# A change to a kernel

A Trainium2 kernel in raw Bass. Each change is traced through the code before it is run; then its result is given, and at the end why.

## The inputs

From the reference program:

~~~python
D_MODEL = 1024
BATCH = 1
SEQ = 1024
DEPTH = 1
EPS = 1e-6
D_CONV = D_MODEL // 2
CONV_K = 3
HEAD_DIM = 64
N_HEADS = (D_MODEL // 2) // HEAD_DIM
N_KV_HEADS = 2
GQA_GROUP = N_HEADS // N_KV_HEADS
D_ATTN = N_HEADS * HEAD_DIM
D_KV = N_KV_HEADS * HEAD_DIM
WINDOW = 128
BLK = 128
D_MIX = D_CONV + D_ATTN
D_IN_PROJ = 3 * D_CONV + D_ATTN + 2 * D_KV
N_EXPERTS = 64
TOP_K = 8
N_GROUPS = 8
TOPK_GROUPS = 4
D_EXPERT = D_MODEL // 4
ROUTED_SCALE = 2.5
MOE_BLK = 128
kernel_name = "hymba_conv_swa_sink_alibi_moe_block"
_drawn_inputs = setup_inputs
def setup_inputs(seed: int = 0) -> dict:
    key = jax.random.key(seed)
    ks = jax.random.split(key, 20)
    f32 = jnp.float32
    nrm = lambda k, shape, scale: jax.random.normal(k, shape, f32) * scale
    gain = lambda k, shape: 1.0 + 0.02 * jax.random.normal(k, shape, f32)
    L = DEPTH
    return {
        "x": jax.random.normal(ks[0], (BATCH, SEQ, D_MODEL), f32),
        "mix_norm_w": gain(ks[1], (L, D_MODEL)),
        "w_in": nrm(ks[2], (L, D_MODEL, D_IN_PROJ), D_MODEL ** -0.5),
        "conv_w": nrm(ks[3], (L, CONV_K, D_CONV), CONV_K ** -0.5),
        "q_norm_w": gain(ks[4], (L, HEAD_DIM)),
        "k_norm_w": gain(ks[5], (L, HEAD_DIM)),
        "sinks": nrm(ks[6], (L, N_HEADS), 0.5),
        "conv_out_norm_w": gain(ks[7], (L, D_CONV)),
        "attn_out_norm_w": gain(ks[8], (L, D_ATTN)),
        "w_out": nrm(ks[9], (L, D_MIX, D_MODEL), D_MIX ** -0.5),
        "ffn_norm_w": gain(ks[10], (L, D_MODEL)),
        "w_router": nrm(ks[11], (L, D_MODEL, N_EXPERTS), D_MODEL ** -0.5),
        "router_bias": nrm(ks[12], (L, N_EXPERTS), 0.01),
        "w_exp_gate": nrm(ks[13], (L, N_EXPERTS, D_MODEL, D_EXPERT), D_MODEL ** -0.5),
        "w_exp_up": nrm(ks[14], (L, N_EXPERTS, D_MODEL, D_EXPERT), D_MODEL ** -0.5),
        "w_exp_down": nrm(ks[15], (L, N_EXPERTS, D_EXPERT, D_MODEL), D_EXPERT ** -0.5),
        "w_sh_gate": nrm(ks[16], (L, D_MODEL, D_EXPERT), D_MODEL ** -0.5),
        "w_sh_up": nrm(ks[17], (L, D_MODEL, D_EXPERT), D_MODEL ** -0.5),
        "w_sh_down": nrm(ks[18], (L, D_EXPERT, D_MODEL), D_EXPERT ** -0.5),
    }
def setup_inputs(seed=0):
    import zlib
    import numpy as np
    out = dict(_drawn_inputs(seed))
    spreads = {}
    factors = {}
    for name, (base, spread) in spreads.items():
        noise = np.random.default_rng([zlib.crc32(name.encode()), seed]).standard_normal(out[name].shape)
        drawn = base * np.exp(spread * noise) if base else spread * noise
        out[name] = __import__('jax').numpy.asarray(drawn.astype(out[name].dtype))
    for name, factor in factors.items():
        out[name] = (out[name] * factor).astype(out[name].dtype)
    return out
~~~

## The kernel

This version passes the check below. Parts that the changes do not touch are left out, as marked.

~~~python
from contextlib import ExitStack
import concourse.bass as bass
from concourse import mybir
F32 = mybir.dt.float32
BF16 = mybir.dt.bfloat16
I32 = mybir.dt.int32
ALU = mybir.AluOpType
ACT = mybir.ActivationFunctionType
AX = mybir.AxisListType
P = 128
EPS = 1e-6
BIG = 1e30
SCALE_ROUTED = 2.5
class Tile:
    def __init__(self, t):
        self.t, self.par, self.buf, self.use = t, t % 2, (t + 1) % 3, t // 3 + 1
        self.rows = slice(t * P, (t + 1) * P)
def hymba_moe(nc, x, mix_norm_w, w_in, conv_w, q_norm_w, k_norm_w, sinks, conv_out_norm_w, attn_out_norm_w,
              w_out, ffn_norm_w, w_router, router_bias, w_exp_gate, w_exp_up, w_exp_down, w_sh_gate, w_sh_up,
              w_sh_down, out):
    S, D = x.shape[1], x.shape[2]
    DC = conv_w.shape[2]
    HD = q_norm_w.shape[1]
    NH = sinks.shape[1]
    DA = NH * HD
    DIN = w_in.shape[2]
    DKV = (DIN - 3 * DC - DA) // 2
    NKV = DKV // HD
    HP = NH // NKV
    NE = w_router.shape[2]
    FE = w_exp_gate.shape[3]
    NG, TOPG, TOPK = 8, 4, 8
    EG = NE // NG
    NT = S // P
    KT = D // P
    FT = FE // P
    assert NT == 8 and KT == 8 and NKV == 2 and DC == DA == 512 and FT == 2
    HB = P // 2
    JMAX = S * TOPK // P + NE // 2
    JT = JMAX + 6
    MIN_JOBS = S * TOPK // P
    ROW = S + HB
    NSLOT = 4
    NSH = NT - 3
    NLATE = NT - NSH
    MERGES = (NSH + 1) // 2
    LATE_SLOT = (NE + 1) % NSLOT
    LATE_LOADS = (NE - NSLOT) // NSLOT + 2
    SLOTW = 3 * KT * FE
    x2, out2 = x[0], out[0]
    mixw_d, convw_d = mix_norm_w[0], conv_w[0]
    with ExitStack() as ctx:
        def sb(name, shape, dt=F32):
            return ctx.enter_context(nc.sbuf_tensor(name, shape, dt))
        def sem(name):
            return ctx.enter_context(nc.semaphore(name))
        u_dram = nc.dram_tensor("u_dram", [S + 2, DC], F32).ap()
        xn_dram = nc.dram_tensor("xn_dram", [S, D], F32).ap()
        xnT_dram = nc.dram_tensor("xnT_dram", [S, D], F32).ap()
        x1_dram = nc.dram_tensor("x1_dram", [S, D], F32).ap()
        table = nc.dram_tensor("slot_table", [NE * ROW, 2], F32).ap()
        psP = ctx.enter_context(nc.psum_tensor("psP", [P, 2, 512], F32))
        psT = ctx.enter_context(nc.psum_tensor("psT", [P, 8, 128], F32))
        psW = ctx.enter_context(nc.psum_tensor("psW", [P, 4, 512], F32))
        WIN = KT * DIN
        wts = sb("wts", [P, WIN + KT * D])
        w_in_sb = wts[:, 0:WIN].rearrange("p (k n) -> p k n", k=KT)
        w_out_sb = wts[:, WIN:WIN + KT * D].rearrange("p (k n) -> p k n", k=KT)
        assert WIN == 3 * SLOTW and KT * D >= SLOTW
        ident = sb("ident", [P, P])
# ... lines 71 to 88 left out
        AREA = 14 * 1024
        area = sb("area", [P, AREA])
        at = [0]
        def cut(words):
            at[0] += words
            assert at[0] <= AREA
            return area[:, at[0] - words:at[0]]
        x_sb = cut(3 * D).rearrange("p (b n) -> p b n", b=3)
        s_sb = cut(NH * 2 * P).rearrange("p (h k) -> p h k", h=NH)
# ... lines 98 to 149 left out
        GUW = KT * FE
# ... lines 151 to 153 left out
        gu1, gu0 = (cut(2 * GUW).rearrange("p (m n) -> p m n", m=2) for _ in range(2))
        hT = [cut(FE).rearrange("p (f n) -> p f n", f=FT) for _ in range(2)]
        base = cut(2 * NE)
        tab_i = cut(JT).bitcast(I32)
        tab_w = cut(JT)
        tabB_i = cut(JT)[0:HB, :].bitcast(I32)
        gu_b = [gu0.rearrange("p m (k f) -> p m k f", k=KT), gu1.rearrange("p m (k f) -> p m k f", k=KT)]
        dn_b = wts[:, NSLOT * SLOTW:NSLOT * SLOTW + FT * D]
        sg, hh = dsq[:, 0:FE], dsq[:, FE:2 * FE]
        xT = [bias[:, b * (NH // 2):(b + 1) * (NH // 2), :].rearrange("p h (a n) -> p (h a) n", n=P) for b in range(2)]
        xT_shared = [uT] + [area[:, o:o + D].rearrange("p (k n) -> p k n", k=KT) for o in (gates_at, gates_at + 2 * DC)] + \
            [xT[0], xT[1]] + [w.rearrange("p (k n) -> p k n", k=KT) for w in
                              (area[:, 2 * D:3 * D], convw[:, :, :].rearrange("p a n -> p (a n)")[:, 0:D], ffnw[:, :])]
        ab = area[:, 5 * D:5 * D + 2 * NLATE * D].rearrange("p (t c n) -> p t c n", t=NLATE, c=2)
        cnt_i = sb("cnt_i", [NE, 2], I32)
        nb_row = sb("nb_row", [NE, P], BF16)
# ... lines 170 to 244 left out
        s_th = sem("th")
        s_hT_ready = sem("hT_ready")
        s_down = sem("down")
        s_y_ready = sem("y_ready")
        s_xT_ready = sem("xT_ready")
        s_idx_cp = sem("idx_cp")
        s_added = [sem("added_out"), sem("added_x1")]
        s_merged = sem("merged")
        s_zero_st = sem("zero_st")
        s_ab = sem("ab_added")
        s_late = sem("late_ready")
        s_late_st = sem("late_st")
        ab_ld = [sem(f"ab_ld{t}") for t in range(NLATE)]
        s_jobs_ld = sem("jobs_ld")
        s_gu_copy = sem("gu_copy")
        s_dn_copy = sem("dn_copy")
        s_x_sq = sem("x_sq")
        x_ld = [sem(f"x_ld{b}") for b in range(3)]
        g_ld = [sem(f"g_ld{b}") for b in range(2)]
        r_ld = [sem(f"xT_ld{b}") for b in range(NT)]
        sh_st = [sem(f"sh_st{b}") for b in range(2)]
        win_ld = [sem(f"win_ld_{g}") for g in ("c", "h", "b", "q", "kv")]
        gu_ld = [sem(f"gu_ld{b}") for b in range(NSLOT)]
        dn_ld = [sem(f"dn_ld{b}") for b in range(NSLOT)]
        carried = {e.engine: sem(f"carried_{n}") for n, e in
                   (("sp", nc.sync), ("pool", nc.gpsimd), ("dve", nc.vector))}
        N_CONST = 11
        GROUPS = [("c", DC, DC), ("h", 2 * DC, DC), ("b", 0, DC), ("q", 3 * DC, DA), ("kv", 3 * DC + DA, 2 * DKV)]
        NGR = len(GROUPS)
        N_RT = NG + 17
        N_SL = 5
        CD = 15
        tiles = [Tile(t) for t in range(NT)]
        def front(step):
            for T in tiles[:-1]:
                N = tiles[T.t + 1]
                NN = tiles[T.t + 2] if T.t + 2 < NT else None
                step(T, N, NN, tiles[T.t - 1] if T.t else None)
        TB, TL = tiles[-2:]
        def side(j):
            return (NSH - j) % 2
        def k_bank(T):
            return 1 - side(0) if T.t == NT - 1 else (NGR * T.t + NGR - 1) % 2
        def shared_place(j):
            return xT_shared[j], r_ld[j]
        def pair_counts(eng, c):
            return (eng.value_load(n_jobs[0:1, 2 + c:3 + c], min_val=MIN_JOBS // 2 - c, max_val=JMAX // 2),
                    eng.value_load(n_jobs[0:1, 4 + c:5 + c], min_val=MIN_JOBS // 4 - c, max_val=JMAX // 4))
        def routed_jobs(eng, c, jobs, counts=None):
            pairs, full = counts or pair_counts(eng, c)
            with eng.Fori(0, full) as i:
                jobs(i * 2, (0, 1))
                jobs(i * 2 + 1, (0, 1))
            two = eng.alloc_register(f"two_{c}")
            eng.reg_load(two, n_jobs[0:1, 6 + c:7 + c])
            with eng.If_ne(two, 0):
                jobs(full * 2, (0, 1))
            one = eng.alloc_register(f"one_{c}")
            eng.reg_load(one, n_jobs[0:1, 8 + c:9 + c])
            with eng.If_ne(one, 0):
                jobs(pairs, (0,))
            return one
        def carry(eng):
            eng.sem_inc(carried[eng.engine], 1)
        def bc(ap, shape):
            return ap.to_broadcast(shape)
        block = ctx.enter_context(nc.Block())
        @block.sync
        def _(sp):
            def load_x(T):
                sp.dma_start(x_sb[:, T.buf], x2[T.rows, :]).then_inc(x_ld[T.buf], 16)
            load_x(tiles[0])
            for g, (_, c0, n) in enumerate(GROUPS):
                sp.dma_start(w_in_sb[:, :, c0:c0 + n], w_in[0].rearrange("(k p) n -> p k n", p=P)[:, :, c0:c0 + n]) \
                  .then_inc(win_ld[g], 16)
                if g == 2:
                    sp.wait_ge(s_const_pool, 15)
            load_x(tiles[1])
            sp.dma_start(w_out_sb, w_out[0].rearrange("(k p) n -> p k n", p=P)).then_inc(s_wout_ld, 16)
            load_x(tiles[2])
            sp.wait_ge(s_const_dve, 6)
            width = NE * ROW // (4 * P)
            sp.dma_start(table.rearrange("(p q j) c -> p q (j c)", p=P, q=4),
                         bc(tabT[:, 0:width, :].rearrange("p j c -> p (j c)").unsqueeze(1), [P, 4, 2 * width])) \
              .then_inc(s_init_st, 16)
            sp.dma_start(u_dram[0:2, :], zrow[:, :]).then_inc(s_init_st, 16)
            sp.wait_ge(s_init_st, 32)
            def shift_u(T):
                sp.wait_ge(s_u_ready, T.t + 1)
                sp.dma_start(u_dram[T.t * P + 2:(T.t + 1) * P + 2, :], u_sb).then_inc(s_u_st, 16)
                sp.wait_ge(s_u_st, (T.t + 1) * 16)
                if T.t:
                    sp.wait_ge(s_conv, T.t * 6)
                sp.dma_start(u1, u_dram[T.t * P + 1:(T.t + 1) * P + 1, :]).then_inc(s_u_ld, 16)
                sp.dma_start(u2, u_dram[T.t * P:(T.t + 1) * P, :]).then_inc(s_u_ld, 16)
            def store_xnT(T):
                sp.wait_ge(s_xnT_ready, T.t + 1)
                sp.dma_start(xnT_dram[T.rows, :], xnT.rearrange("p k n -> p (k n)")).then_inc(s_xnT_st, 16)
# ... lines 343 to 358 left out
            def load_gu(slot, gate, up):
                w = wts[:, slot * SLOTW:slot * SLOTW + 2 * GUW]
                sp.dma_start(w[:, 0:GUW], gate.rearrange("(p k) f -> p (k f)", k=KT)).then_inc(gu_ld[slot], 16)
                sp.dma_start(w[:, GUW:2 * GUW], up.rearrange("(p k) f -> p (k f)", k=KT)).then_inc(gu_ld[slot], 16)
            def load_dn(slot, down):
                w = wts[:, slot * SLOTW + 2 * GUW:(slot + 1) * SLOTW]
                sp.dma_start(w, down.rearrange("(p k) f -> p (k f)", k=FT)).then_inc(dn_ld[slot], 16)
            def load_w(slot, gate, up, down):
                load_gu(slot, gate, up)
                load_dn(slot, down)
            def shared_xT(j):
                buf, ld = shared_place(j)
                sp.dma_start(buf.rearrange("p k n -> p (k n)"), xnT_dram[j * P:(j + 1) * P, :]).then_inc(ld, 16)
            def shared_out(j):
                sp.wait_ge(s_y_ready, j + 1)
                sp.dma_start(out2[j * P:(j + 1) * P, :], ysb[:, side(j)]).then_inc(sh_st[side(j)], 16)
            sp.wait_ge(s_xnT_st, 16 * (NT - 2))
# ... lines 376 to 388 left out
            sp.wait_ge(s_xnT_st, 16 * (NT - 1))
            shared_xT(6)
            sp.wait_ge(s_x1_ready, NT)
            load_w(3, w_exp_gate[0, 2], w_exp_up[0, 2], w_exp_down[0, 2])
            sp.wait_ge(x1_st[TL.par], (TL.t // 2 + 1) * 16)
            sp.wait_ge(s_xn_ready, 3 * NT)
            shared_xT(5)
            store_xnT(TL)
            shared_out(0)
            shared_out(1)
            shared_out(2)
            sp.wait_ge(s_sc_tab, 16 * NT * 8)
            sp.wait_ge(s_xnT_st, 16 * NT)
            sp.wait_ge(s_xn_ready, 3 * NT)
            shared_xT(7)
            for j in range(3, NSH - 1):
                shared_out(j)
            def expert(w, e):
                return w[0, bass.ds(e, 1)].rearrange("a k f -> (a k) f")
            sp.wait_ge(s_down, NSH)
            load_w(0, w_exp_gate[0, 3], w_exp_up[0, 3], w_exp_down[0, 3])
            shared_out(NSH - 1)
            sp.wait_ge(s_n_jobs, 4)
            with sp.Fori(0, (NE - NSLOT) // NSLOT) as i:
                for k in range(NSLOT):
                    e = i * NSLOT + NSLOT + k
                    slot = (k + 1) % NSLOT
                    ended_at = sp.value_load(jend_i[0:1, bass.ds(e - NSLOT, 1)], min_val=0, max_val=JMAX)
                    sp.wait_ge(s_gu, ended_at + NSH)
                    load_gu(slot, expert(w_exp_gate, e), expert(w_exp_up, e))
                    sp.wait_ge(s_down, ended_at + NSH)
                    load_dn(slot, expert(w_exp_down, e))
            ended_at = sp.value_load(jend_i[0:1, NE - NSLOT:NE - NSLOT + 1], min_val=0, max_val=JMAX)
            sp.wait_ge(s_gu, ended_at + NSH)
            load_gu(LATE_SLOT, w_sh_gate[0], w_sh_up[0])
            sp.wait_ge(s_down, ended_at + NSH)
            load_dn(LATE_SLOT, w_sh_down[0])
            n = sp.value_load(n_jobs[0:1, 0:1], min_val=MIN_JOBS, max_val=JMAX)
            for b in range(2):
                sp.wait_ge(s_added[b], n * 16)
            carry(sp)
            sp.wait_ge(s_gu_copy, n + 2)
            for t in range(NLATE):
                r = slice((NSH + t) * P, (NSH + t + 1) * P)
                sp.dma_start(ab[:, t, 0], out2[r, :]).then_inc(ab_ld[t], 16)
                sp.dma_start(ab[:, t, 1], x1_dram[r, :]).then_inc(ab_ld[t], 16)
            for t in range(NLATE):
                sp.wait_ge(s_late, t + 1)
                sp.dma_start(out2[(NSH + t) * P:(NSH + t + 1) * P, :], ab[:, t, 1]).then_inc(s_late_st, 16)
            sp.wait_ge(s_merged, 16 * MERGES)
            sp.wait_ge(s_late_st, 16 * NLATE)
            carry(sp)
        @block.gpsimd
        def _(pool):
            def const(dst, src):
                pool.dma_start(dst, src, allow_slow_non_contiguous=True).then_inc(s_const_ld, 16)
            pool.dma_start(mixw[:, :], mix_norm_w[0].rearrange("(k p) -> p k", p=P),
                           allow_slow_non_contiguous=True).then_inc(s_mixw_ld, 16)
            nc.gpsimd.memset(minus_half[:, :], -0.5).then_inc(s_const_pool, 1)
            nc.gpsimd.memset(ident[:, :], 0.0).then_inc(s_const_pool, 1)
            pool.wait_ge(s_const_pool, 2)
            nc.gpsimd.affine_select(out=ident[:, :], in_=ident[:, :], compare_op=ALU.not_equal, fill=1.0, base=0,
                                    pattern=[[-1, P]], channel_multiplier=1).then_inc(s_const_pool, 1)
            def rsqrt(out_, in_, n, sem_, before):
                pool.wait_ge(sem_, before)
                nc.gpsimd.tensor_tensor(out_, in_, minus_half[:, 0:n], ALU.pow).then_inc(sem_, 1)
            def rsqrt_x(T):
                rsqrt(st_x[:, 2:3], st_x[:, 1:2], 1, s_x_rms, T.t * 2 + 1)
            rsqrt_x(tiles[0])
            const(outw[:, 0:KT // 2], conv_out_norm_w[0].rearrange("(k p) -> p k", p=P))
            const(outw[:, KT // 2:KT], attn_out_norm_w[0].rearrange("(k p) -> p k", p=P))
            for h in range(NKV):
                const(qw[h * HD:(h + 1) * HD, :], q_norm_w[0].rearrange("(p a) -> p a", a=1))
                const(kw[h * HD:(h + 1) * HD, :], k_norm_w[0].rearrange("(p a) -> p a", a=1))
            const(sink[:, :], sinks[0].partition_broadcast(P))
            const(convw[:, :, :].rearrange("p k n -> p (k n)"), conv_w[0].rearrange("k n -> (k n)").partition_broadcast(P))
            const(ffnw[:, :], ffn_norm_w[0].partition_broadcast(P))
            const(rbias[:, :], router_bias[0].partition_broadcast(P))
            const(wr[:, :, :].rearrange("p k n -> p (k n)"), w_router[0].rearrange("(p k) n -> p (k n)", k=KT))
            nc.gpsimd.memset(ones_bf[:, :], 1.0).then_inc(s_const_pool, 1)
            nc.gpsimd.memset(tri_bf[:, :], 1.0).then_inc(s_const_pool, 1)
            nc.gpsimd.memset(upper_bf[:, :], 1.0).then_inc(s_const_pool, 1)
            nc.gpsimd.memset(gtri[:, :, :], 1.0).then_inc(s_const_pool, 1)
            pool.wait_ge(s_const_pool, 7)
            nc.gpsimd.affine_select(out=tri_bf[:, :], in_=tri_bf[:, :], compare_op=ALU.is_gt, fill=0.0, base=0,
                                    pattern=[[1, P]], channel_multiplier=-1).then_inc(s_const_pool, 1)
            nc.gpsimd.affine_select(out=upper_bf[:, 0:NE], in_=upper_bf[:, 0:NE], compare_op=ALU.is_gt, fill=0.0,
# ... lines 476 to 487 left out
            def store(T):
                pool.wait_ge(s_xn_ready, (T.t + 1) * 3)
                pool.dma_start(xn_dram[T.rows, :], xn).then_inc(s_xn_st, 16)
                pool.dma_start(x1_dram[T.rows, :], x_sb[:, T.buf]).then_inc(x1_st[T.par], 16)
            def rsqrt_qk(T):
                rsqrt(st_q[:, 2, :], st_q[:, 1, :], NH + NKV, s_qk_norm, T.t * 8 + 5)
            def rsqrt_yc(T):
                rsqrt(st_y[:, 2, 0:1], st_y[:, 1, 0:1], 1, s_yc_rms, T.t * 2 + 1)
            def rsqrt_ya(T):
                rsqrt(st_y[:, 2, 1:2], st_y[:, 1, 1:2], 1, s_ya_rms, T.t * 2 + 1)
            def rsqrt_xn(T):
                rsqrt(st_n[:, 2:3], st_n[:, 1:2], 1, s_xn_ready, T.t * 3 + 1)
            def scatter_slots(t):
                if t == 0:
                    pool.wait_ge(s_init_st, 32)
                pool.wait_ge(s_slots, N_SL * (t + 1))
                for j in range(8):
                    n = t * 8 + j
                    pool.indirect_dma_start(out=table[:, :],
                                            out_offset=bass.IndirectOffsetOnAxis(ap=slot_i[:, n:n + 1], axis=0),
                                            in_=pay[:, t, j, :], in_offset=None).then_inc(s_sc_tab, 16)
# ... lines 509 to 540 left out
            def gather(j, par, copies):
                pool.wait_ge(s_xg_t, j - (NSH + 1))
                nc.gpsimd.tensor_copy(gidx[:, par:par + 1], tab_i[:, bass.ds(j - NSH, 1)]).then_inc(s_idx_cp, 1)
                pool.wait_ge(s_idx_cp, copies + 1)
                carry(pool)
                pool.indirect_dma_start(out=xg[:, par], out_offset=None, in_=xn_dram[:, :],
                                        in_offset=bass.IndirectOffsetOnAxis(ap=gidx[:, par:par + 1], axis=0),
                                        bounds_check=S - 1, oob_is_err=False).then_inc(g_ld[par], 16)
            def first_gather(r):
                if r >= 2:
                    pool.wait_ge(s_xg_t, r - 1)
                pool.indirect_dma_start(out=xg[:, r % 2], out_offset=None, in_=xn_dram[:, :],
                                        in_offset=bass.IndirectOffsetOnAxis(ap=tab_i[:, r:r + 1], axis=0),
                                        bounds_check=S - 1, oob_is_err=False).then_inc(g_ld[r % 2], 16)
            def scatter(j, par, copies):
                nc.gpsimd.tensor_copy(sidx[0][:, par:par + 1], tab_i[0:HB, bass.ds(j - NSH, 1)]).then_inc(s_idx_cp, 1)
                nc.gpsimd.tensor_copy(sidx[1][:, par:par + 1], tabB_i[:, bass.ds(j - NSH, 1)]).then_inc(s_idx_cp, 1)
                pool.wait_ge(s_idx_cp, copies + 2)
                pool.wait_ge(s_y_ready, j + 1)
                for b in range(2):
                    pool.wait_ge(sh_st[b], 16 * ((NSH + b) // 2))
                for b in range(2):
                    r = slice(b * HB, (b + 1) * HB)
                    pool.wait_ge(s_added[b], (j - NSH) * 16)
                    carry(pool)
                    pool.indirect_dma_start(out=(out2, x1_dram)[b][:, :],
                                            out_offset=bass.IndirectOffsetOnAxis(ap=sidx[b][:, par:par + 1], axis=0),
                                            in_=ysb[r, par], in_offset=None, bounds_check=S - 1,
                                            oob_is_err=False, compute_op=ALU.add).then_inc(s_added[b], 16)
            pool.wait_ge(x1_st[0], 8 * NT)
            pool.wait_ge(x1_st[1], 8 * NT)
            pool.wait_ge(s_zero_st, 16)
            pool.wait_ge(s_tab, 1)
            for r in range(4):
                first_gather(r)
            pool.wait_ge(s_tab, 3)
            pool.wait_ge(s_n_jobs, 4)
            n = pool.value_load(n_jobs[0:1, 0:1], min_val=MIN_JOBS, max_val=JMAX)
            def jobs(i, ks):
                for k in ks:
                    j = i * 2 + (NSH + k)
                    gather(j + 4, k, i * 6 + 3 * k)
                    scatter(j, k, i * 6 + (1 + 3 * k))
            routed_jobs(pool, 0, jobs)
            pool.wait_ge(g_ld[0], ((n + 5) // 2) * 16)
            pool.wait_ge(g_ld[1], ((n + 4) // 2) * 16)
            for b in range(2):
                pool.wait_ge(s_added[b], n * 16)
            carry(pool)
            for a in range(MERGES):
                r = slice(2 * a * P, min(2 * a + 2, NSH) * P)
                pool.dma_start(out2[r, :].rearrange("(p r) n -> p (r n)", r=2),
                               x1_dram[r, :].rearrange("(p r) n -> p (r n)", r=2),
                               accum_op=ALU.add, max_dma_last_dim=8192).then_inc(s_merged, 16)
        @block.tensor
        def _(pe):
            def mm(out_, lhsT, rhs, start, stop):
                return nc.tensor.matmul(out_, lhsT, rhs, start=start, stop=stop)
            def t_x(T):
                pe.wait_ge(x_ld[T.buf], T.use * 16)
                if T.t == 1:
                    pe.wait_ge(s_uT_ready, 1)
                for k in range(KT):
                    i = nc.tensor.transpose(psT[:, k, :], x_sb[:, T.buf, k * P:(k + 1) * P], ident[:, :])
                i.then_inc(s_tx, 1)
            def project(T, g, ks=range(KT)):
                _, c0, n = GROUPS[g]
                bank = (NGR * T.t + g) % 2
                if 0 in ks:
                    if g == 0:
                        pe.wait_ge(s_uT_ready, T.t + 1)
                    if T.t or g >= 2:
                        pe.wait_ge(s_proj_out, T.t * NGR + (g - 1))
                for k in ks:
                    i = mm(psP[:, bank, 0:n], uT[:, k, :], w_in_sb[:, k, c0:c0 + n], k == 0, k == KT - 1)
                if KT - 1 in ks:
                    i.then_inc(s_proj, 1)
            def t_qk(T):
                pe.wait_ge(s_qk_norm, (T.t + 1) * 8)
                for hp in range(HP):
                    nc.tensor.transpose(psW[:, 0, hp * P:(hp + 1) * P], qn[:, hp * P:(hp + 1) * P], ident[:, :])
                nc.tensor.transpose(psP[:, k_bank(T), 2 * P:3 * P], kn[:, :], ident[:, :]).then_inc(s_tqk, 1)
            def scores(T):
                pe.wait_ge(s_qkT, (T.t + 1) * 2)
                if T.t:
                    pe.wait_ge(s_x1_ready, T.t)
                if T.t >= 2:
                    pe.wait_ge(s_pos_ready, T.t - 1)
                for hp in range(HP):
                    for half in range(0 if T.t else 1, 2):
                        for kv in range(NKV):
                            r = slice(kv * HD, (kv + 1) * HD)
                            h = kv * HP + hp
                            o = psW[:, h // 2, ((h % 2) * 2 + half) * P:((h % 2) * 2 + half + 1) * P]
                            i = mm(o, qT[r, hp, :], kT[r, T.par if half else 1 - T.par, :], True, True)
                i.then_inc(s_scores, 1)
            def t_p(T, first, part=None):
                pe.wait_ge(s_exps, (T.t + 1) * 9 if part is None else T.t * 9 + (part + 1) * HP)
                for h in range(NH) if part is None else range(part * HP, (part + 1) * HP):
                    for half in range(1 if first else 0, 2):
                        n = h * 2 + half
                        i = nc.tensor.transpose(psW[:, n // 4, (n % 4) * P:(n % 4 + 1) * P],
                                                s_sb[:, h, half * P:(half + 1) * P], ident[:, :])
                i.then_inc(s_pt_half if part == 0 else s_pt, 1)
            def p_v(T, first, part=None):
                if part == 0:
                    pe.wait_ge(s_pT_half, 1)
                else:
                    pe.wait_ge(s_pT_ready, T.t + 1)
                for h in range(NH) if part is None else range(part * HP, (part + 1) * HP):
                    v = slice(DKV + (h // HP) * HD, DKV + (h // HP + 1) * HD)
                    o = psW[:, 0, h * HD:(h + 1) * HD]
                    if not first:
                        mm(o, pT[:, 2 * h, :], kv_sb[:, 1 - T.par, v], True, False)
                    i = mm(o, pT[:, 2 * h + 1, :], kv_sb[:, T.par, v], first, True)
                if part != 0:
                    i.then_inc(s_pv, 1)
            def t_y(T):
                pe.wait_ge(s_yc_scaled, T.t + 1)
                pe.wait_ge(s_ya_scaled, T.t + 1)
                if T.t:
                    pe.wait_ge(s_xnT_ready, T.t)
                else:
                    pe.wait_ge(s_uT_ready, 2)
                for k in range(KT):
                    i = nc.tensor.transpose(psT[:, k, :], ys[:, k * P:(k + 1) * P], ident[:, :])
                i.then_inc(s_ty, 1)
            def out_project(T, n):
                if n == 0:
                    pe.wait_ge(s_yT_ready, T.t + 1)
                for k in range(KT):
                    i = mm(psW[:, 2 + n, :], yT[:, k, :], w_out_sb[:, k, n * 512:(n + 1) * 512], k == 0, k == KT - 1)
                if n == 1:
                    i.then_inc(s_outproj, 1)
            def t_xn(T):
                pe.wait_ge(s_xn_ready, (T.t + 1) * 3)
                for k in range(KT):
                    i = nc.tensor.transpose(psT[:, k, :], xn[:, k * P:(k + 1) * P], ident[:, :])
                i.then_inc(s_txn, 1)
            def router(T):
                pe.wait_ge(s_xnT_ready, T.t + 1)
                for k in range(KT):
                    i = mm(psW[:, 1, 0:NE], xnT[:, k, :], wr[:, k, :], k == 0, k == KT - 1)
                i.then_inc(s_logits, 1)
            def position(T):
                pe.wait_ge(s_route, (T.t + 1) * N_RT)
                mm(psW[:, 1, 0:NE], ones_bf[:, :], msum[:, T.t, :], True, False)
                mm(psW[:, 1, 0:NE], tri_bf[:, :], m_all[:, T.t, :], False, False)
                mm(psW[:, 1, 0:NE], ones_bf[:, :], eo_bf[:, :], False, True).then_inc(s_position, 1)
            def step(T, N, NN, B):
                first = B is None
                if N:
                    project(N, 0, range(0, 6 if first else KT))
                if first:
                    t_qk(T)
# ... lines 696 to 716 left out
                if N:
                    project(N, 3, range(5 if first else 3, KT))
                    project(N, 4, range(0, 4))
                t_y(T)
                if N:
                    project(N, 4, range(4, KT))
                if first:
                    pe.wait_ge(s_wout_ld, 16)
                out_project(T, 0)
                if N:
                    t_qk(N)
                if B:
                    position(B)
                if NN:
                    t_x(NN)
                out_project(T, 1)
            def t_job(j, par, nth):
                pe.wait_ge(g_ld[par], nth * 16)
                if not (isinstance(j, int) and j == NSH):
                    pe.wait_ge(s_xT_ready, j - NSH)
                for k in range(KT):
                    i = nc.tensor.transpose(psT[:, k, :], xg[:, par, k * P:(k + 1) * P], ident[:, :])
                i.then_inc(s_xg_t, 1)
            def gate_up_late(t, ks):
                buf, ld = shared_place(NSH + t)
                if 0 in ks:
                    pe.wait_ge(ld, 16)
                    pe.wait_ge(gu_ld[LATE_SLOT], 32 * LATE_LOADS)
                    if t >= 2:
                        pe.wait_ge(s_hT_ready, n + (NSH + t - 1))
                w = wts[:, LATE_SLOT * SLOTW:LATE_SLOT * SLOTW + 2 * GUW].rearrange("p (m k f) -> p m k f", m=2, k=KT)
                for k in ks:
                    i = mm(psP[:, t % 2, :].rearrange("p (m f) -> p m f", m=2), buf[:, k, :], w[:, :, k, :], k == 0,
                           k == KT - 1)
                if KT - 1 in ks:
                    i.then_inc(s_gu, 1)
            def t_h_late(j, t):
                pe.wait_ge(s_h_ready, j + (t + 1))
                for f in range(FT):
                    i = nc.tensor.transpose(psP[:, t % 2, f * P:(f + 1) * P], hh[:, f * P:(f + 1) * P], ident[:, :])
                i.then_inc(s_th, 1)
            def down_late(j, t):
                pe.wait_ge(s_hT_ready, j + (t + 1))
                pe.wait_ge(dn_ld[LATE_SLOT], 16 * LATE_LOADS)
                if t == 0:
                    pe.wait_ge(s_y_ready, j)
                else:
                    pe.wait_ge(s_late, t)
                for n in range(2):
                    for f in range(FT):
                        o = LATE_SLOT * SLOTW + 2 * GUW + f * D + n * 512
                        i = mm(psW[:, 2 + n, :], hT[(t + 1) % 2][:, f, :], wts[:, o:o + 512], f == 0, f == FT - 1)
                i.then_inc(s_down, 1)
            def gate_up(j, ks=range(KT)):
                buf, ld = shared_place(j)
                if 0 in ks:
                    pe.wait_ge(ld, 16)
                    if j >= 2:
                        pe.wait_ge(s_hT_ready, j - 1)
                w = wts[:, 0:2 * GUW].rearrange("p (m k f) -> p m k f", m=2, k=KT)
                for k in ks:
                    i = mm(psP[:, side(j), :].rearrange("p (m f) -> p m f", m=2), buf[:, k, :], w[:, :, k, :], k == 0,
                           k == KT - 1)
                if KT - 1 in ks:
                    i.then_inc(s_gu, 1)
            def gate_up_halves(j, par, w0):
                pe.wait_ge(s_xT_ready, j - (NSH - 1))
                pe.wait_ge(s_hT_ready, j - 1)
                pe.wait_ge(s_gu_copy, j - (NSH - 1))
                w = wts[:, bass.ds(w0, 2 * GUW)].rearrange("p (m k f) -> p m k f", m=2, k=KT)
                for k in range(KT):
                    mm(psP[0:HB, par, :].rearrange("p (m f) -> p m f", m=2), xT[par][:, k, 0:HB], w[:, :, k, :], k == 0,
                       k == KT - 1)
                    i = mm(psP[HB:P, par, :].rearrange("p (m f) -> p m f", m=2), xT[par][:, k, HB:P], gu_b[par][:, :, k, :],
                           k == 0, k == KT - 1)
                i.then_inc(s_gu, 1)
            def t_h(j, to):
                pe.wait_ge(s_h_ready, j + 1)
                for f in range(FT):
                    i = nc.tensor.transpose(to[:, f * P:(f + 1) * P], hh[:, f * P:(f + 1) * P], ident[:, :])
                i.then_inc(s_th, 1)
            def down(j, ns=(0, 1)):
                if 0 in ns:
                    pe.wait_ge(s_hT_ready, j + 1)
                    pe.wait_ge(dn_ld[0], 16)
                    if j >= 1:
                        pe.wait_ge(s_y_ready, j)
                for n in ns:
                    for f in range(FT):
                        o = 2 * GUW + f * D + n * 512
                        i = mm(psW[:, 2 + n, :], hT[1 - side(j)][:, f, :], wts[:, o:o + 512], f == 0, f == FT - 1)
                if 1 in ns:
                    i.then_inc(s_down, 1)
            def down_halves(j, w0):
                pe.wait_ge(s_hT_ready, j + 1)
                pe.wait_ge(s_y_ready, j)
                pe.wait_ge(s_dn_copy, j - (NSH - 2))
                for n in range(2):
                    for f in range(FT):
                        o = f * D + n * 512
                        mm(psW[0:HB, 2 + n, :], hT[0][:, f, 0:HB], wts[:, bass.ds(w0 + (2 * GUW + o), 512)], f == 0,
                           f == FT - 1)
                        i = mm(psW[HB:P, 2 + n, :], hT[0][:, f, HB:P], dn_b[:, o:o + 512], f == 0, f == FT - 1)
                i.then_inc(s_down, 1)
            pe.wait_ge(s_const_pool, 3)
# ... lines 822 to 859 left out
            pe.wait_ge(s_pos_ready, NT)
            mm(psW[0:NE, 1, 0:1], msum[:, NT, :], ones_bf[:, 0:1], True, True).then_inc(s_pre_pe, 1)
            gate_up(3, range(1, 4))
            pe.wait_ge(s_post, 4)
            mm(psW[:, 0, 0:2 * NE], nb_row[:, :], upper_bf[:, :], True, True)
            mm(psW[0:NE, 0, 2 * NE:2 * NE + 1], upper_bf[:, NE:2 * NE], nb2[:, 1:2], True, True) \
                .then_inc(s_post_pe, 1)
            gate_up(3, range(4, KT))
            pe.wait_ge(s_post, 6)
            mm(psW[:, 1, 0:2 * JT], ones_bf[0:NE, :], ended[:, :], True, True)
            mm(psW[0:JMAX, 1, 256:258], ended[:, 0:JMAX], nb2[:, :], True, True)
            mm(psW[0:JMAX, 1, 258:260], ended[:, JT:JT + JMAX], nb2[:, :], True, True).then_inc(s_post_pe, 1)
            t_h(2, psP[:, side(2), :])
            down(1)
# ... lines 874 to 889 left out
            def jobs(i, ks):
                for k in ks:
                    r = i * 2 + k
                    was = pe.value_load(ring_i[0:1, bass.ds(r, 1)], min_val=0, max_val=NE)
                    now = pe.value_load(ring_i[0:1, bass.ds(r + 1, 1)], min_val=1, max_val=NE)
                    gate_up_halves(r + NSH, k, (now % NSLOT) * SLOTW)
                    down_halves(r + NSH - 1, (was % NSLOT) * SLOTW)
                    t_job(r + NSH + 2, k, i + 2)
                    t_h(r + NSH, psW[:, 0, :])
# ... lines 899 to 912 left out
        def _(act):
            A = nc.scalar.activation
            def x_square(T):
                act.wait_ge(x_ld[T.buf], T.use * 16)
                A(junk[:, :], x_sb[:, T.buf], ACT.Square, accum_out=st_x[:, 0:1]).then_inc(s_x_sq, 1)
# ... lines 918 to 939 left out
            def read_qk(T):
                act.wait_ge(s_tqk, T.t + 1)
                if T.t:
                    act.wait_ge(s_scores, T.t)
                A(qT.rearrange("p h n -> p (h n)"), psW[:, 0, :], ACT.Copy, scale=qw[:, 0:1]).then_inc(s_qkT, 1)
                A(kT[:, T.par, :], psP[:, k_bank(T), 2 * P:3 * P], ACT.Copy, scale=kw[:, 0:1]).then_inc(s_qkT, 1)
            def exps(T, first):
                a = P if first else 0
                act.wait_ge(s_soft, (T.t + 1) * 5)
                for h in range(NH):
                    A(s_sb[:, h, a:2 * P], s_sb[:, h, a:2 * P], ACT.Exp, bias=st_s[:, 2, h:h + 1],
                      accum_out=st_s[:, 4, h:h + 1]).then_inc(s_exps, 1)
                A(st_s[:, 5, :], st_s[:, 3, :], ACT.Exp).then_inc(s_exps, 1)
            def read_p(T, first):
                act.wait_ge(s_pt, T.t + 1)
                if first:
                    act.wait_ge(s_init_st, 32)
                    act.wait_ge(s_const_dve, CD + 3 + NH)
                    A(pT[:, :, :].rearrange("p (h a) k -> p h a k", a=2)[:, :, 1, :],
                      psW[:, :, :].rearrange("p b (a c k) -> p (b a) c k", a=2, c=2)[:, :, 1, :], ACT.Copy) \
                        .then_inc(s_pT_ready, 1)
                else:
                    act.wait_ge(s_pv, T.t)
                    A(pT.rearrange("p h k -> p (h k)"), psW[:, :, :].rearrange("p b n -> p (b n)"), ACT.Copy) \
                        .then_inc(s_pT_ready, 1)
            def y_conv_square(T):
                act.wait_ge(s_conv, (T.t + 1) * 6)
                A(junk[:, 0:DC], y_conv, ACT.Square, accum_out=st_y[:, 0, 0:1]).then_inc(s_yc_sq, 1)
            def y_conv_scale(T):
                act.wait_ge(s_yc_rms, (T.t + 1) * 2)
                A(y_conv, y_conv, ACT.Copy, scale=st_y[:, 2, 0:1]).then_inc(s_yc_scaled, 1)
            def y_attn_square(T):
                act.wait_ge(s_o_norm, (T.t + 1) * 3)
                A(junk[:, DC:2 * DC], y_attn, ACT.Square, accum_out=st_y[:, 0, 1:2]).then_inc(s_ya_sq, 1)
            def y_attn_scale(T):
                act.wait_ge(s_ya_rms, (T.t + 1) * 2)
                A(y_attn, y_attn, ACT.Copy, scale=st_y[:, 2, 1:2]).then_inc(s_ya_scaled, 1)
            def x1_square(T):
                act.wait_ge(s_x1_ready, T.t + 1)
                A(junk[:, :], x_sb[:, T.buf], ACT.Square, accum_out=st_n[:, 0:1]).then_inc(s_x1_sq, 1)
            def read_xn(T):
                act.wait_ge(s_txn, T.t + 1)
                act.wait_ge(s_outproj, T.t + 1)
                A(xnT, psT[:, :, :], ACT.Copy).then_inc(s_xnT_ready, 1)
            def sigmoid(T):
                act.wait_ge(s_logits, T.t + 1)
                act.wait_ge(s_yT_ready, T.t + 1)
                A(sc[:, :], psW[:, 1, 0:NE], ACT.Sigmoid).then_inc(s_sigm, 1)
# ... lines 988 to 1025 left out
            def silu(j, par):
                act.wait_ge(s_gu, j + 1)
                if not (isinstance(j, int) and j == 0):
                    act.wait_ge(s_h_ready, j)
                A(sg, psP[:, par, 0:FE], ACT.Silu).then_inc(s_silu, 1)
            def read_h(j):
                act.wait_ge(s_th, j + 1)
                if isinstance(j, int) and j < NSH:
                    if j >= 2:
                        act.wait_ge(s_down, j - 1)
                    A(hT[1 - side(j)].rearrange("p f n -> p (f n)"), psP[:, side(j), 0:FE], ACT.Copy).then_inc(s_hT_ready, 1)
                else:
                    act.wait_ge(s_down, j)
                    A(hT[0].rearrange("p f n -> p (f n)"), psW[:, 0, 0:FE], ACT.Copy).then_inc(s_hT_ready, 1)
            def read_y(j, par, static):
                act.wait_ge(s_down, j + 1)
                if static:
                    for b in range(2):
                        act.wait_ge(sh_st[b], 16 * ((NSH + b) // 2))
                else:
                    act.wait_ge(s_added[0], (j - (NSH + 1)) * 16)
                    act.wait_ge(s_added[1], (j - (NSH + 1)) * 16)
                A(ysb[:, par], psW[:, 2:4, :].rearrange("p a n -> p (a n)"), ACT.Copy).then_inc(s_y_ready, 1)
            x1_square(TB)
            exps(TL, False)
# ... lines 1051 to 1078 left out
            def jobs(i, ks):
                for k in ks:
                    j = i * 2 + (NSH + 2 + k)
                    silu(j, k)
                    read_y(j - 1, 1 - k, False)
                    read_h(j)
# ... lines 1085 to 1089 left out
            for t in range(NLATE):
                silu(n_less_2 + (NSH + 2 + t), t % 2)
                act.wait_ge(s_th, n_less_2 + (NSH + 3 + t))
                act.wait_ge(s_down, n_less_2 + (NSH + 1 + t))
                A(hT[(t + 1) % 2].rearrange("p f n -> p (f n)"), psP[:, t % 2, 0:FE], ACT.Copy).then_inc(s_hT_ready, 1)
        @block.vector
        def _(dve):
            V = nc.vector
            def mean_eps(tmp, src, n, sem_):
                V.tensor_scalar(tmp, src, 1.0 / n, EPS, ALU.mult, ALU.add).then_inc(sem_, 1)
# ... lines 1100 to 1129 left out
            def x_rms(T):
                dve.wait_ge(s_x_sq, T.t + 1)
                mean_eps(st_x[:, 1:2], st_x[:, 0:1], D, s_x_rms)
            def read_uT(T):
                dve.wait_ge(s_tx, T.t + 1)
                if T.t:
                    dve.wait_ge(s_proj, T.t * NGR)
                V.tensor_tensor(uT, psT[:, :, :], bc(mixw[:, :].unsqueeze(2), [P, KT, P]), ALU.mult) \
                 .then_inc(s_uT_ready, 1)
            def u_mul(T):
                dve.wait_ge(s_proj_out, T.t * NGR + 2)
                V.tensor_tensor(u_sb, c_sb, h_sb, ALU.mult).then_inc(s_u_ready, 1)
# ... lines 1142 to 1153 left out
            def conv_gate(T):
                dve.wait_ge(s_conv, T.t * 6 + 5)
                dve.wait_ge(s_proj_out, T.t * NGR + 3)
                if T.t:
                    dve.wait_ge(s_ty, T.t)
                V.tensor_tensor(y_conv, u2, b_sb, ALU.mult).then_inc(s_conv, 1)
            def y_conv_rms(T):
                dve.wait_ge(s_yc_sq, T.t + 1)
                mean_eps(st_y[:, 1, 0:1], st_y[:, 0, 0:1], DC, s_yc_rms)
# ... lines 1163 to 1187 left out
            def soft_a(T, first):
                a = P if first else 0
                dve.wait_ge(s_scores, T.t + 1)
                if not first:
# ... lines 1192 to 1196 left out
            def soft_b(T, first):
                a = P if first else 0
                b = T.t * 5
                dve.wait_ge(s_soft, b + 1)
# ... lines 1201 to 1219 left out
            def y_attn_rms(T):
                dve.wait_ge(s_ya_sq, T.t + 1)
                mean_eps(st_y[:, 1, 1:2], st_y[:, 0, 1:2], DA, s_ya_rms)
            def read_yT(T):
                dve.wait_ge(s_ty, T.t + 1)
                if T.t:
                    dve.wait_ge(s_logits, T.t)
                    dve.wait_ge(s_xnT_st, T.t * 16)
                V.tensor_tensor(yT, psT[:, :, :], bc(outw[:, :].unsqueeze(2), [P, KT, P]), ALU.mult) \
                 .then_inc(s_yT_ready, 1)
            def x1_add(T):
                dve.wait_ge(s_outproj, T.t + 1)
                V.tensor_tensor(x_sb[:, T.buf], psW[:, 2:4, :].rearrange("p a n -> p (a n)"), x_sb[:, T.buf], ALU.add) \
                 .then_inc(s_x1_ready, 1)
            def xn_rms(T):
                dve.wait_ge(s_x1_sq, T.t + 1)
                if T.t:
                    dve.wait_ge(s_txn, T.t)
                    dve.wait_ge(s_xn_st, T.t * 16)
                mean_eps(st_n[:, 1:2], st_n[:, 0:1], D, s_xn_ready)
            def xn_scale(T):
                dve.wait_ge(s_xn_ready, T.t * 3 + 2)
                V.scalar_tensor_tensor(out=xn.rearrange("t (k p) -> t p k", k=KT),
                                       in0=x_sb[:, T.buf].rearrange("t (p k) -> t p k", k=KT), scalar=st_n[:, 2:3],
                                       in1=ffnw[:, :].rearrange("t (p k) -> t p k", k=KT), op0=ALU.mult,
                                       op1=ALU.mult).then_inc(s_xn_ready, 1)
# ... lines 1246 to 1248 left out
                def done(i, wait=True):
                    i.then_inc(s_route, 1)
                    n[0] += 1
                    if wait:
                        dve.wait_ge(s_route, b + n[0])
# ... lines 1254 to 1283 left out
            def read_pos(T):
                dve.wait_ge(s_position, T.t + 1)
                V.scalar_tensor_tensor(out=addr[:, :], in0=psW[:, 1, 0:NE], scalar=1.0,
                                       in1=m_all[:, T.t, :], op0=ALU.add,
                                       op1=ALU.mult).then_inc(s_pos_ready, 1)
# ... lines 1289 to 1346 left out
            def read_xT(j, par):
                dve.wait_ge(s_xg_t, j - (NSH - 1))
                dve.wait_ge(s_gu, j - 1)
                V.tensor_copy(xT[par], psT[:, :, :]).then_inc(s_xT_ready, 1)
            def h_mul(j, par, w):
                dve.wait_ge(s_silu, j + 1)
                if not (isinstance(j, int) and j == 0):
                    dve.wait_ge(s_th, j)
                V.scalar_tensor_tensor(out=hh.rearrange("t (f p) -> t p f", f=FT),
                                       in0=sg.rearrange("t (p f) -> t p f", f=FT), scalar=w,
                                       in1=psP[:, par, FE:2 * FE].rearrange("t (p f) -> t p f", f=FT),
                                       op0=ALU.mult, op1=ALU.mult).then_inc(s_h_ready, 1)
            front(step)
            def read_tab():
                dve.wait_ge(s_tab_t, 1)
                V.tensor_copy(tab_i, psW[:, 1, 0:JT]).then_inc(s_tab, 1)
                V.tensor_copy(tab_w, psW[:, 1, P:P + JT]).then_inc(s_tab, 1)
                V.tensor_copy(tabB_i, psW[0:HB, 1, 2 * P:2 * P + JT]).then_inc(s_tab, 1)
            def read_shared(j, par):
                dve.wait_ge(s_down, j + 1)
                if j >= 2:
                    dve.wait_ge(sh_st[par], 16 * (j // 2))
                V.tensor_copy(ysb[:, par], psW[:, 2:4, :].rearrange("p a n -> p (a n)")).then_inc(s_y_ready, 1)
            def loaded(ld, e, n):
                for sl in range(NSLOT):
                    loads = (e + (NSLOT - sl)) // NSLOT
                    dve.wait_ge(ld[sl], (loads + (1 >> loads)) * n)
            def copy_gu(r, par):
                e = dve.value_load(ringB_i[0:1, bass.ds(r, 1)], min_val=1, max_val=NE)
                loaded(gu_ld, e, 32)
                V.tensor_copy(gu_b[par].rearrange("p m k f -> p m (k f)"),
                              wts[:, bass.ds((e % NSLOT) * SLOTW, 2 * GUW)].rearrange("p (m n) -> p m n", m=2)) \
                 .then_inc(s_gu_copy, 1)
            def copy_dn(r):
                e = dve.value_load(ringB_i[0:1, bass.ds(r, 1)], min_val=1, max_val=NE)
                dve.wait_ge(s_down, r + NSH)
                loaded(dn_ld, e, 16)
                V.tensor_copy(dn_b, wts[:, bass.ds((e % NSLOT) * SLOTW + 2 * GUW, FT * D)]).then_inc(s_dn_copy, 1)
            x1_add(TB)
            xn_rms(TB)
# ... lines 1387 to 1453 left out
            V.scalar_tensor_tensor(out=n_jobs[:, 6:8], in0=n_jobs[:, 4:6], scalar=-2.0, in1=n_jobs[:, 2:4],
                                   op0=ALU.mult, op1=ALU.add).then_inc(s_n_jobs, 1)
            V.scalar_tensor_tensor(out=n_jobs[:, 8:10], in0=n_jobs[:, 2:4], scalar=-2.0, in1=n_jobs[:, 0:2],
                                   op0=ALU.mult, op1=ALU.add).then_inc(s_n_jobs, 1)
            dve.wait_ge(s_post_pe, 5)
            h_mul(3, side(3), one_col[:, 0:1])
            read_shared(1, side(1))
            h_mul(4, side(4), one_col[:, 0:1])
            read_tab()
            read_shared(2, side(2))
            dve.wait_ge(s_gu, 3)
            dve.wait_ge(s_xnT_st, 16 * NT)
            copy_gu(0, 0)
            read_xT(NSH, 0)
            read_shared(3, side(3))
            dve.wait_ge(dn_ld[0], 16)
            V.tensor_copy(dn_b, wts[:, 2 * GUW:2 * GUW + FT * D]).then_inc(s_dn_copy, 1)
            read_xT(NSH + 1, 1)
            dve.wait_ge(s_xn_st, 16 * NT)
            copy_gu(1, 1)
            h_mul(NSH, 0, tab_w[:, 0:1])
            read_shared(NSH - 1, side(NSH - 1))
            read_xT(NSH + 2, 0)
            copy_dn(0)
            copy_gu(2, 0)
            h_mul(NSH + 1, 1, tab_w[:, 1:2])
            read_xT(NSH + 3, 1)
            copy_dn(1)
            copy_gu(3, 1)
            def jobs(i, ks):
                for k in ks:
                    r = i * 2 + (2 + k)
                    h_mul(r + NSH, k, tab_w[:, bass.ds(r, 1)])
                    copy_dn(r)
                    read_xT(r + (NSH + 2), k)
                    copy_gu(r + 2, k)
            routed_jobs(dve, 1, jobs)
            less_2 = dve.value_load(n_jobs[0:1, 1:2], min_val=MIN_JOBS - 2, max_val=JMAX - 2)
            def late_out(t):
                dve.wait_ge(ab_ld[t], 32)
                V.tensor_tensor(ab[:, t, 0], ab[:, t, 0], ab[:, t, 1], ALU.add).then_inc(s_ab, 1)
                dve.wait_ge(s_ab, t + 1)
                dve.wait_ge(s_down, less_2 + (NSH + 3 + t))
                V.tensor_tensor(ab[:, t, 1], psW[:, 2:4, :].rearrange("p a n -> p (a n)"), ab[:, t, 0], ALU.add) \
                 .then_inc(s_late, 1)
            for t in range(NLATE):
                h_mul(less_2 + (NSH + 2 + t), t % 2, one_col[:, 0:1])
                if t:
                    late_out(t - 1)
            late_out(NLATE - 1)
_INS = ["x", "mix_norm_w", "w_in", "conv_w", "q_norm_w", "k_norm_w", "sinks", "conv_out_norm_w", "attn_out_norm_w",
        "w_out", "ffn_norm_w", "w_router", "router_bias", "w_exp_gate", "w_exp_up", "w_exp_down", "w_sh_gate",
        "w_sh_up", "w_sh_down"]
def kernel(**inputs):
    import numpy as _np
    import concourse.bacc as _bacc
    from concourse import mybir as _mybir
    from concourse.bass_utils import run_bass_kernel_spmd as _run
    nc = _bacc.Bacc("TRN2", target_bir_lowering=False, num_devices=1)
    arrays, args = {}, []
    for name in _INS:
        a = _np.ascontiguousarray(inputs[name])
        arrays[f"in_{name}_dram"] = a
        args.append(nc.dram_tensor(f"in_{name}_dram", a.shape, _mybir.dt.from_np(a.dtype), kind="ExternalInput").ap())
    shape = inputs["x"].shape
    args.append(nc.dram_tensor("out_0_dram", shape, _mybir.dt.from_np(_np.dtype("float32")),
                               kind="ExternalOutput").ap())
    hymba_moe(nc, *args)
    r = _run(nc, [arrays], core_ids=[0])
    return r.results[0]["out_0_dram"]
~~~

## The check

Each version is built for the chip and then run in the instruction-level simulator with its race detector on. The run must end, and the outputs must be finite and agree with the reference within bounds. A version can fail by a data race, a semaphore race, a deadlock, NaN or inf, wrong values, a read of memory that it has not written, or a refusal by the build. The simulator fills memory that was never written with NaN and refuses most reads of bytes that still belong to an earlier tile.

## Change 1, to the kernel above

~~~diff
--- before.py
+++ after.py
@@ -285,6 +285,8 @@
             return (NSH - j) % 2
         def k_bank(T):
             return 1 - side(0) if T.t == NT - 1 else (NGR * T.t + NGR - 1) % 2
+        def late_bank(t):
+            return 2 * ((t + 1) % 2)
         def shared_place(j):
             return xT_shared[j], r_ld[j]
         def pair_counts(eng, c):
@@ -429,6 +431,8 @@
             carry(sp)
             sp.wait_ge(s_gu_copy, n + 2)
             for t in range(NLATE):
+                if t == 1:
+                    sp.wait_ge(s_merged, 16 * MERGES)
                 r = slice((NSH + t) * P, (NSH + t + 1) * P)
                 sp.dma_start(ab[:, t, 0], out2[r, :]).then_inc(ab_ld[t], 16)
                 sp.dma_start(ab[:, t, 1], x1_dram[r, :]).then_inc(ab_ld[t], 16)
@@ -587,6 +591,7 @@
             for b in range(2):
                 pool.wait_ge(s_added[b], n * 16)
             carry(pool)
+            pool.wait_ge(ab_ld[0], 32)
             for a in range(MERGES):
                 r = slice(2 * a * P, min(2 * a + 2, NSH) * P)
                 pool.dma_start(out2[r, :].rearrange("(p r) n -> p (r n)", r=2),
@@ -758,14 +763,13 @@
             def down_late(j, t):
                 pe.wait_ge(s_hT_ready, j + (t + 1))
                 pe.wait_ge(dn_ld[LATE_SLOT], 16 * LATE_LOADS)
-                if t == 0:
-                    pe.wait_ge(s_y_ready, j)
-                else:
-                    pe.wait_ge(s_late, t)
+                pe.wait_ge(s_y_ready, j)
+                if t >= 2:
+                    pe.wait_ge(s_late, t - 1)
                 for n in range(2):
                     for f in range(FT):
                         o = LATE_SLOT * SLOTW + 2 * GUW + f * D + n * 512
-                        i = mm(psW[:, 2 + n, :], hT[(t + 1) % 2][:, f, :], wts[:, o:o + 512], f == 0, f == FT - 1)
+                        i = mm(psW[:, late_bank(t) + n, :], hT[(t + 1) % 2][:, f, :], wts[:, o:o + 512], f == 0, f == FT - 1)
                 i.then_inc(s_down, 1)
             def gate_up(j, ks=range(KT)):
                 buf, ld = shared_place(j)
@@ -1494,7 +1498,7 @@
                 V.tensor_tensor(ab[:, t, 0], ab[:, t, 0], ab[:, t, 1], ALU.add).then_inc(s_ab, 1)
                 dve.wait_ge(s_ab, t + 1)
                 dve.wait_ge(s_down, less_2 + (NSH + 3 + t))
-                V.tensor_tensor(ab[:, t, 1], psW[:, 2:4, :].rearrange("p a n -> p (a n)"), ab[:, t, 0], ALU.add) \
+                V.tensor_tensor(ab[:, t, 1], psW[:, late_bank(t):late_bank(t) + 2, :].rearrange("p a n -> p (a n)"), ab[:, t, 0], ALU.add) \
                  .then_inc(s_late, 1)
             for t in range(NLATE):
                 h_mul(less_2 + (NSH + 2 + t), t % 2, one_col[:, 0:1])
~~~

### Trace

1. Hunks in order.
 - New helper `late_bank(t)`, returning 2, 0, 2 for t = 0, 1, 2 (psW bank index).
 - SP: before the `ab` loads of t = 1, a wait on `s_merged` for 16*MERGES.
 - Pool: before the merges, a wait on `ab_ld[0]` for 32.
 - PE `down_late`: `s_y_ready >= j` for every t. `s_late >= t` (t >= 1) becomes `s_late >= t - 1` (t >= 2). The output moves to psW banks `late_bank(t)+n`.
 - DVE `late_out`: reads psW `late_bank(t)` to `late_bank(t)+2`.

2. Constants: NT = 8, NSH = 5, NLATE = 3, MERGES = (5+1)//2 = 3, so `s_merged` reaches 48. The merge loop issues a = 0, 1, 2, each adding 16: total 48. Both SP waits, the new one and the old one at the end, can be met.

3. Could the new SP and Pool waits form a cycle? SP reaches the loop after `s_added[b] >= n*16` and `s_gu_copy >= n + 2`. It issues both t = 0 loads, which give `ab_ld[0]` = 32, and only then waits for `s_merged`. Pool waits for `s_added`, carries, waits for `ab_ld[0] >= 32`, then merges. SP needs nothing from the merges before the t = 0 loads. The `s_added` increments come from scatters that Pool issued before its own wait. The order is loads 0, merges, loads 1 and 2: no cycle.

4. Does a stalled `ab_ld[1]` hold up something Pool or SP needs? DVE order is h_mul(0), h_mul(1), late_out(0), h_mul(2), late_out(1), late_out(2). `late_out(0)` needs `ab_ld[0]` and `s_down`, neither depending on the merges. `late_out(1)` needs `ab_ld[1]`, which needs the merges, and these need only `ab_ld[0]`. SP's stores wait on `s_late` after all loads are issued; the loads do not wait on `s_late`. The chain ends.

 `s_gu_copy >= n + 2` is met by DVE copies inside and before the routed loop, ahead of any late_out.

5. DRAM ranges. Merge a = 2 covers rows 512 to min(6,5)*128 = 640; merges together cover 0 to 639. Late loads and stores cover rows 640 to 1023 of out2 and x1_dram. They are disjoint whichever comes first, and the loads still follow all `s_added` completions. Each load pair uses its own `ab_ld[t]`: two DMAs of 16, full count 32, which the Trainium skill's "DMA: Bandwidth & Descriptors" requires before data is known to have landed. Nothing else increments `ab_ld[0]`, so Pool's wait at 32 is not ambiguous.

6. `down_late` by hand. `s_hT_ready >= j + (t+1)` fixes j as the number of earlier jobs, n + 5; the call lines are not printed, but `n + (NSH + t - 1)` in `gate_up_late` fits this.
 - t = 0: waits hT n+6, y n+5; writes banks 2, 3. The last ACT `read_y` of those banks is done.
 - t = 1: waits hT n+7, y n+5; writes banks 0, 1.
 - t = 2: waits hT n+8, y n+5, `s_late >= 1`; writes banks 2, 3. `late_out(0)`, their reader, increments `s_late` to 1. The write follows the read.
 `s_y_ready` is not incremented by a late job, and j is the same for all t, so the wait at t = 1 and 2 is one already met at t = 0.

7. Is bank 0 free at t = 1? In routed jobs `t_h(r + NSH, psW[:, 0, :])` writes it and ACT `read_h` reads `psW[:, 0, 0:FE]`, then increments `s_hT_ready`. The last routed read makes the count n+5. PE waits for n+7 before writing, so every bank 0 read is over. Late transposes go to psP (`t_h_late`) and the late ACT copies read psP, so neither returns to bank 0.

8. Is bank 1 free at t = 1? Its last printed reader is `read_tab` on DVE (`psW[:, 1, 0:JT]`, then P and 2*P offsets). Pool waits `s_tab >= 3` before the job loop's gathers; those raise `g_ld`, and PE's `t_job` waits on `g_ld` at `nth = i + 2` and beyond. With n >= 64 jobs, PE has passed such a wait long before `down_late`. That orders bank 1 by semaphores, with no reliance on queue order.

9. PSUM collisions. The Trainium skill's "PSUM — Partial Sum Buffer" says that two engines on one bank and quadrant at once is an error.
 - PE t = 1 on banks 0, 1 against DVE late_out(0) on 2, 3: different banks.
 - PE t = 2 on 2, 3 against late_out(1) on 0, 1: different banks.
 - late_out(1) waits `s_down >= n-2+5+3+1 = n+7`, and that is routed and shared n+5 plus late 0 and 1. late_out(2) waits n+8. Correct.

10. What did the removed waits also protect? `s_late >= 1` at t = 1 held PE behind DVE's late_out(0).
 - hT: t = 2 writes hT[1] after `s_down >= n+6`, that is, after down_late(0) read it. t = 1 writes hT[0] after `s_down >= n+5`, past all routed downs.
 - psP[0] at gate_up_late(2): needs hT n+6, set by the ACT copy of late 0, which followed `s_th` and thus h_mul(0)'s read of that bank.
 - hh: h_mul waits `s_th`, unchanged.
 - psP transposes wait for `s_h_ready`, unchanged.
 None depended on `s_late`.

11. Accumulation and shape. Each bank gets f = 0 with start and f = 1 with stop over all 512 columns, so stale contents and bits of banks 0, 1 do not enter. One matmul fills exactly one bank of 512 fp32. The DVE slice 0:2 or 2:4 rearranges to 1024 columns, matching `ab[:, t, 0]`, and the instruction has one PSUM input, which is legal. `late_bank` is defined before the blocks that call it.

12. `ab` lifetime. The t = 1 and 2 loads only move later; t = 0 keeps its earlier guards. late_out(t) still waits for `ab_ld[t] >= 32`, and the SP store waits for `s_late >= t+1`. No new overlap appears.

13. Weighing. No fault was found. The riskiest new access is the t = 1 matmul into psW banks 0 and 1, where the routed transposes and the table lived. It is closed by `pe.wait_ge(s_hT_ready, j + (t + 1))` for bank 0 and by Pool's `pool.wait_ge(s_tab, 3)` through `g_ld` for bank 1. The reuse of banks 2, 3 at t = 2 is closed by `s_late >= 1`. The unprinted PE tail is the remaining uncertainty. The forecast is a pass.

Verdict before the run: it passes the check (chance of passing: 93 in 100).

### Result

The version passed the check. It also gave the right result on a Trainium2 chip.

## Why change 1 passed

A near version failed with a semaphore race:

~~~text
SemaphoreRace: SP (I-348) waits for semaphore $172 merged >= 32, which can be met by Pool (I-1176) (incremented it to 16), Pool (I-1177) (incremented it to 32) and also by Pool (I-1177) (incremented it to 32), Pool (I-1178) (incremented it to 48): on hardware the wait may pass after either.
~~~

From that version to this one:

~~~diff
--- before.py
+++ after.py
@@ -433,5 +433,5 @@
             for t in range(NLATE):
                 if t == 1:
-                    sp.wait_ge(s_merged, 16 * (MERGES - 1))
+                    sp.wait_ge(s_merged, 16 * MERGES)
                 r = slice((NSH + t) * P, (NSH + t + 1) * P)
                 sp.dma_start(ab[:, t, 0], out2[r, :]).then_inc(ab_ld[t], 16)
~~~

The new wait most easily broken is the one SP makes on `s_merged`. Pool issues three merge DMAs with nothing between them, each with `.then_inc(s_merged, 16)`, so up to three are in flight on one semaphore. The passing version waits for `16 * MERGES` = 48, the total, which only the completion of all three can give.

The near version waited for `16 * (MERGES - 1)` = 32. The message says that this value can be met by the increments of I-1176 and I-1177, or by those of I-1177 and I-1178, so the wait names no particular two merges. The Trainium skill's "DMA: Bandwidth & Descriptors" gives the same rule: each engine posts its own +1, and DMAs in flight that share a semaphore can fill each other's count. The one differing line, `sp.wait_ge(s_merged, 16 * MERGES)`, removes this.

The 48 is also reachable without a cycle: Pool's `pool.wait_ge(ab_ld[0], 32)` needs only the t = 0 loads, which SP issues before its wait.

In PSUM, the t = 1 write to banks 0 and 1 is held by `pe.wait_ge(s_hT_ready, j + (t + 1))`, and the t = 2 reuse of banks 2 and 3 by `pe.wait_ge(s_late, t - 1)`.

The trace in hindsight. The forecast was right. Step 2 decided the point that the near version broke: three increments of 16 make 48, and both SP waits ask for 48. It showed only that the waits can be met, and did not say that a partial count of merges in flight would be ambiguous; step 5 applied that reasoning to `ab_ld` alone. Steps 3 and 4 rightly exclude a cycle, and steps 6 to 10 close the bank and buffer risks.

Step 6 took j from a neighbouring expression because the `down_late` calls are left out, and step 8 rested on `t_job` calls, of which the one in the loop is printed. The pass settles the doubt in step 13 about the unprinted PE tail for the simulator, and the chip run gave the right result.

To carry over. When a wait is added on a semaphore that several DMAs in flight increment, check that it asks for the total of all its increments, or that each increment it does not count is ordered after the wait or after the increments it counts, since otherwise a smaller multiple of 16 does not tell which have landed. Then check that, up to the last DMA which that wait counts, the issuing queue needs nothing that comes after that wait.
